# A change to a kernel

A Trainium2 kernel in raw Bass. Each change is traced through the code before it is run; then its result is given, and at the end why.

## The inputs

From the reference program:

~~~python
D_MODEL = 1024
BATCH = 1
SEQ = 256
DEPTH = 4
N_MIXERS = 3
N_META = 16
BLOCK_Q = 128
RMS_EPS = 1e-6
SB_HEADS = 8
SB_HEAD_DIM = D_MODEL // SB_HEADS
SB_SCALE = 1.0 / math.sqrt(SB_HEAD_DIM)
MLA_HEADS = 8
MLA_NOPE_DIM = 128
MLA_ROPE_DIM = 64
MLA_V_DIM = 128
MLA_Q_RANK = 3 * D_MODEL // 8
MLA_KV_RANK = D_MODEL // 4
MLA_SCALE = 1.0 / math.sqrt(MLA_NOPE_DIM + MLA_ROPE_DIM)
ROPE_THETA = 10000.0
RW_HEAD_DIM = 64
RW_HEADS = D_MODEL // RW_HEAD_DIM
RW_DECAY_LORA = 64
RW_A_LORA = 64
RW_GATE_LORA = 160
RW_LN_EPS = 64e-5
D_FF = ((8 * D_MODEL // 3 + 127) // 128) * 128
N_SB = (DEPTH + 2) // 3
N_MLA = (DEPTH + 1) // 3
N_RWKV = DEPTH // 3
kernel_name = 'hybrid_sb_mla_rwkv7_macaron'
_drawn_inputs = setup_inputs
def setup_inputs(seed: int = 0) -> dict:
    key = jax.random.key(seed)
    counter = [0]
    def nxt():
        counter[0] += 1
        return jax.random.fold_in(key, counter[0])
    def nrm(shape, scale):
        return jax.random.normal(nxt(), shape, jnp.float32) * scale
    def gain(shape):
        return 1.0 + nrm(shape, 0.05)
    d = D_MODEL
    mla_in_w = MLA_Q_RANK + MLA_KV_RANK + MLA_ROPE_DIM
    return {
        'x': nrm((BATCH, SEQ, d), 1.0),
        'meta_tokens': nrm((N_META, d), 1.0),
        'norm_gains': gain((DEPTH, 3, 2, d)),
        'ffn_w_in': nrm((DEPTH, 2, d, 2 * D_FF), d ** -0.5),
        'ffn_w_out': nrm((DEPTH, 2, D_FF, d), D_FF ** -0.5),
        'sb_w_in': nrm((N_SB, d, 3 * SB_HEADS * SB_HEAD_DIM), d ** -0.5),
        'sb_w_out': nrm((N_SB, SB_HEADS * SB_HEAD_DIM, d), (SB_HEADS * SB_HEAD_DIM) ** -0.5),
        'mla_w_in': nrm((N_MLA, d, mla_in_w), d ** -0.5),
        'mla_q_norm': gain((N_MLA, MLA_Q_RANK)),
        'mla_kv_norm': gain((N_MLA, MLA_KV_RANK)),
        'mla_w_uq': nrm((N_MLA, MLA_Q_RANK, MLA_HEADS * (MLA_NOPE_DIM + MLA_ROPE_DIM)), MLA_Q_RANK ** -0.5),
        'mla_w_ukv': nrm((N_MLA, MLA_KV_RANK, MLA_HEADS * (MLA_NOPE_DIM + MLA_V_DIM)), MLA_KV_RANK ** -0.5),
        'mla_w_out': nrm((N_MLA, MLA_HEADS * MLA_V_DIM, d), (MLA_HEADS * MLA_V_DIM) ** -0.5),
        'rw_mix': jax.random.uniform(nxt(), (N_RWKV, 6, d), jnp.float32),
        'rw_w_in': nrm((N_RWKV, 3, d, d), d ** -0.5),
        'rw_w0': jax.random.uniform(nxt(), (N_RWKV, d), jnp.float32, -6.0, -1.0),
        'rw_w1': nrm((N_RWKV, d, RW_DECAY_LORA), d ** -0.5),
        'rw_w2': nrm((N_RWKV, RW_DECAY_LORA, d), 0.3 * RW_DECAY_LORA ** -0.5),
        'rw_a0': nrm((N_RWKV, d), 0.1),
        'rw_a1': nrm((N_RWKV, d, RW_A_LORA), d ** -0.5),
        'rw_a2': nrm((N_RWKV, RW_A_LORA, d), 0.3 * RW_A_LORA ** -0.5),
        'rw_g1': nrm((N_RWKV, d, RW_GATE_LORA), d ** -0.5),
        'rw_g2': nrm((N_RWKV, RW_GATE_LORA, d), RW_GATE_LORA ** -0.5),
        'rw_k_k': 0.85 + nrm((N_RWKV, d), 0.05),
        'rw_k_a': gain((N_RWKV, d)),
        'rw_r_k': nrm((N_RWKV, RW_HEADS, RW_HEAD_DIM), 0.1),
        'rw_ln_w': gain((N_RWKV, d)),
        'rw_ln_b': nrm((N_RWKV, d), 0.01),
        'rw_w_out': nrm((N_RWKV, d, d), d ** -0.5),
    }
def setup_inputs(seed=0):
    import zlib
    import numpy as np
    out = dict(_drawn_inputs(seed))
    spreads = {}
    factors = {'rw_w1': 4.462, 'rw_w2': 4.647, 'rw_a0': 2.753, 'rw_ln_b': 8.0}
    for name, (base, spread) in spreads.items():
        noise = np.random.default_rng([zlib.crc32(name.encode()), seed]).standard_normal(out[name].shape)
        drawn = base * np.exp(spread * noise) if base else spread * noise
        out[name] = __import__('jax').numpy.asarray(drawn.astype(out[name].dtype))
    for name, factor in factors.items():
        out[name] = (out[name] * factor).astype(out[name].dtype)
    return out
~~~

## The kernel

This version passes the check below. Parts that the changes do not touch are left out, as marked.

~~~python
from contextlib import ExitStack
import numpy as np
import concourse.bass as bass
from concourse import mybir
from concourse.alu_op_type import AluOpType as ALU
ACT = mybir.ActivationFunctionType
AX = mybir.AxisListType
F32, F32R, BF16 = mybir.dt.float32, mybir.dt.float32r, mybir.dt.bfloat16
P = 128
D = 1024
DT_ = D // P
META, SEQ = 16, 256
L = META + SEQ
# ... lines 14 to 18 left out
RING = 4
CAP = 11
EPS = 1e-6
# ... lines 22 to 28 stand in the diff
TC = 64
LP = 320
# ... lines 31 to 35 left out
class Section:
    def __init__(self, name, start, units, blocks, array, first):
        self.name, self.start, self.units, self.blocks, self.array, self.first = name, start, units, blocks, array, first
        self.iters = units // RING
# ... lines 40 to 62 left out
class Steps:
    def __init__(self, eng, sem):
        self.eng, self.sem, self.n = eng, sem, 0
    def link(self, ins):
        ins.then_inc(self.sem, 1)
        self.n += 1
        self.eng.wait_ge(self.sem, self.n)
def build(nc, A, out, layers):
    secs = sections(plan_of(layers))
    ctx = ExitStack()
    with ctx:
        sb = lambda name, shape, dt=F32: ctx.enter_context(nc.sbuf_tensor(name, shape, dt))
        sem = lambda name: ctx.enter_context(nc.semaphore(name))
# ... lines 76 to 78 left out
        sq = sb("sq", [P, 2, L])
        pend, pad1 = sb("pend", [P, DT_, NCH - 1]), sb("pad1", [P, 1])
        acc, std, rstd = sb("acc", [P, L]), sb("std", [P, L]), sb("rstd", [P, L])
        xr = sb("xr", [P, L])
# ... lines 83 to 87 left out
        ident, ones = consts[:, 0:P], consts[:, P:2 * P]
        ntri, nones = consts[:, 2 * P:3 * P], consts[:, 3 * P:4 * P]
        eps_col, eps4_col, one_col = (consts[:, 7 * P + 16 + k:7 * P + 17 + k] for k in range(3))
        ln_eps_col = consts[:, 7 * P + 19:7 * P + 20]
# ... lines 92 to 95 left out
        bank = [ctx.enter_context(nc.psum_tensor(f"bank{b}", [P, 512], F32)) for b in range(8)]
# ... lines 97 to 99 left out
        with ExitStack() as place:
            ps = lambda name, shape, dt=F32: place.enter_context(nc.sbuf_tensor(name, shape, dt))
            hid_hi, hid_lo = ps("hid_hi", [P, FT, L], F32R), ps("hid_lo", [P, FT, L], F32R)
            gs, up, sg, hid = (ps(n, [P, 2, L]) for n in ("gs", "up", "sg", "hid"))
        with ExitStack() as place:
            ps = lambda name, shape, dt=F32: place.enter_context(nc.sbuf_tensor(name, shape, dt))
            qkv = ps("qkv", [P, 24, L])
            vt = ps("vt", [P, 3, D])
            zraw, zneg, zexp, zln, zsp, prob = (ps(n, [P, 2, CAUSAL]) for n in ("zraw", "zneg", "zexp", "zln", "zsp", "prob"))
        with ExitStack() as place:
            ps = lambda name, shape, dt=F32: place.enter_context(nc.sbuf_tensor(name, shape, dt))
# ... lines 111 to 122 left out
        with ExitStack() as place:
            ps = lambda name, shape, dt=F32: place.enter_context(nc.sbuf_tensor(name, shape, dt))
            before = ps("before", [P, 4 * DT_ * L])
            r_, k_, w_, a_, v_ = (ps(n, [P, DT_, LP]) for n in ("r_", "k_", "w_", "a_", "v_"))
            g_ = ps("g_", [P, DT_, L])
        with ExitStack() as place:
            ps = lambda name, shape, dt=F32: place.enter_context(nc.sbuf_tensor(name, shape, dt))
            xx, lt = ps("xx", [P, DT_, L]), ps("lt", [P, 4, L])
            lr_hi, lr_lo = ps("lr_hi", [P, 4, L], F32R), ps("lr_lo", [P, 4, L], F32R)
        with ExitStack() as place:
            ps = lambda name, shape, dt=F32: place.enter_context(nc.sbuf_tensor(name, shape, dt))
            cs, ex, ex2, ex3 = (ps(n, [P, DT_, L]) for n in ("cs", "ex", "ex2", "ex3"))
        xplace.close()
        with ExitStack() as place:
            ps = lambda name, shape, dt=F32: place.enter_context(nc.sbuf_tensor(name, shape, dt))
# ... lines 138 to 141 left out
            ysq, ystd, yrs = (ps(n, [P, 2, L]) for n in ("ysq", "ystd", "yrs"))
# ... lines 143 to 156 left out
        loaded, consts_loaded = sem("loaded"), sem("consts_loaded")
        raw_arrived = [sem(f"raw_arrived{s}") for s in range(RING)]
        hi_ready, lo_ready = sem("hi_ready"), sem("lo_ready")
# ... lines 160 to 168 stand in the diff
        cbf_ready = sem("cbf_ready")
        z_ready, zraw_ready, zneg_ready, zexp_ready, zln_ready = sem("z_ready"), sem("zraw_ready"), sem("zneg_ready"), sem("zexp_ready"), sem("zln_ready")
        zsp_ready, r_ready = sem("zsp_ready"), sem("r_ready")
        o_ready, ohi_ready = sem("o_ready"), sem("ohi_ready")
        vt_done = sem("vt_done")
        rot_ready = sem("rot_ready")
# ... lines 175 to 181 stand in the diff
        level0_made, tinv0_ready, inv0_ready, aml_ready, tinv_ready = (sem(n) for n in ("level0_made", "tinv0_ready", "inv0_ready", "aml_ready", "tinv_ready"))
        u_done, sa_done, s_done, out_done = (sem(n) for n in ("u_done", "sa_done", "s_done", "out_done"))
        ysq_ready, var_done, yrs_ready, yrs_spread = (sem(n) for n in ("ysq_ready", "var_done", "yrs_ready", "yrs_spread"))
        scaled_gate_ready, offset_made, offset_ready, yg_ready = (sem(n) for n in ("scaled_gate_ready", "offset_made", "offset_ready", "yg_ready"))
        dve_chain = sem("dve_chain")
        stored = sem("stored")
        block = ctx.enter_context(nc.Block())
        def rounds(eng, sec, body, ahead, peel=False):
            if peel:
                body(0, lambda s: ahead(sec, 1, s))
            if sec.iters > 1 + peel:
# ... lines 193 to 202 left out
        uses_at = {}
        @block.tensor
        def _(pe):
# ... lines 206 to 215 left out
            def product(sec, block_of, ready, only=None, each_tile=False, first=None):
# ... lines 217 to 252 left out
                for b, c in firsts.items():
                    uses[b] += c * sec.iters
            def rounds_plain(eng, sec, body, start=0):
                if sec.iters > 1 + start:
                    with eng.Fori(start, sec.iters) as i:
# ... lines 258 to 260 left out
            x_parts, hid_parts = (x_hi, x_lo), (hid_hi, hid_lo)
            def x_ready_first(count=DT_, last_slot=0):
# ... lines 263 to 282 stand in the diff
                        pe.wait_ge(bank_free[s], uses[s] + 1)
# ... lines 284 to 289 stand in the diff
                            nc.tensor.matmul(o, wh, x_lo[:, k, cols()], start=False, stop=False)
# ... lines 291 to 298 stand in the diff
                k = HALF * (s % 2) + j
                return 2 * (s // 2), k, hid_parts, k == 0, k == FT - 1
            def sum_squares(count, b):
                for k in range(count):
                    pe.wait_ge(sq_ready, n["sq"] + 1)
                    nc.tensor.matmul(bank[b][:, 0:L], ones, sq[:, n["sq"] % 2, :], start=(k == 0),
                                     stop=(k == count - 1)).then_inc(sq_free, 1)
                    n["sq"] += 1
            def sum_output(after):
                n["sq"] += DT_
                pe.wait_ge(sq_free, 1 + n["sq"] - n["kept"])
                nc.tensor.matmul(bank[4][:, cols()], ones, acc[:, cols()], start=True, stop=False)
                pe.wait_ge(sq_ready, n["sq"])
                nc.tensor.matmul(bank[4][:, cols()], ones, sq[:, (n["sq"] - 1) % 2, cols()], start=False, stop=True).then_inc(sum_done, 1)
# ... lines 313 to 342 left out
            def stick_breaking(cut):
# ... lines 344 to 384 left out
                n["cut"] = cut
# ... lines 386 to 388 left out
            def latent_attention(cut):
# ... lines 390 to 392 left out
                        return (g // 8) % 4, g % 8, x_parts, g % 8 == 0, g % 8 == 7
                    return thirds
# ... lines 395 to 402 stand in the diff
                        sum_squares(3, 5)
                for i in range(2):
# ... lines 405 to 463 left out
            def time_mixing(cut):
# ... lines 465 to 475 left out
                def head_sums(tiles, first_bank, banks):
                    for k in tiles:
                        b = first_bank + k % banks
                        claim(b)
                        nc.tensor.matmul(bank[b][:, 0:L], bones, ex[:, k, :], start=True, stop=True).then_inc(head_sum, 1)
# ... lines 481 to 619 left out
            def head_outputs_and_projection(sec):
                def outputs(p):
                    claim(2 * p)
                    claim(2 * p + 1)
                    for heads in (((2 * p, 0), (2 * p + 1, 1)), ((2 * p, 1), (2 * p + 1, 0))):
                        for T in range(NCH):
                            width = min(TC, L - TC * T)
# ... lines 627 to 644 left out
                def spread_roots(half):
                    pe.wait_ge(yrs_ready, half + 1)
                    for k in range(4 * half, 4 * half + 4):
                        b = 4 * half + (k + 1) % 4
                        claim(b)
                        nc.tensor.matmul(bank[b][:, 0:L], spread(k), yrs[0:8, half, :], start=True, stop=True).then_inc(yrs_spread, 1)
# ... lines 651 to 688 left out
        def _(sp):
# ... lines 690 to 703 left out
            sp.dma_start(consts[:, :], A["consts"]).then_inc(consts_loaded, 16)
            sp.dma_start(vecs[:, :], A["vecs"]).then_inc(consts_loaded, 16)
            for sec in secs:
# ... lines 707 to 711 left out
                elif sec.iters > start:
# ... lines 713 to 718 left out
            sp.wait_ge(h_ready, DT_ * 3 * len(layers))
            sp.dma_start(out, h[:, :, META:L]).then_inc(stored, 16)
# ... lines 721 to 727 stand in the diff
                u = sec.start + RING * i + s
                act.wait_ge(raw_arrived[s], 16 * (sec.start // RING + i + 1))
                if not first:
                    act.wait_ge(unit_used, u - RING + 1)
                nc.scalar.activation(w_hi[:, s, 0:sec.blocks * P], raw[:, s, 0:sec.blocks * P],
                                     ACT.Copy).then_inc(hi_ready, 1)
# ... lines 734 to 742 stand in the diff
                    square(src, n["sq"] + k, n["sq"] + k)
                n["sq"] += len(tiles)
# ... lines 745 to 751 stand in the diff
                for k in range(k0, k0 + count):
                    n["xf"] += 1
                    act.wait_ge(xf_ready, n["xf"])
                    nc.scalar.activation(x_hi[:, k, :], m[:, k, :], ACT.Copy).then_inc(xhi_ready, 1)
            def residual_norm_in():
                n["h"] += DT_
                norm_in([h[:, k, :] for k in range(DT_)], D, lambda k: act.wait_ge(h_ready, n["h"] - DT_ + k + 1), False)
            def gained(layer, sub, first=False):
                for k in range(DT_):
# ... lines 761 to 763 left out
                    nc.scalar.activation(x_hi[:, k, cols()], h[:, k, cols()], ACT.Copy, scale=gain(layer, sub, 0, k)).then_inc(hg_hi_ready, 1)
                    if not first:
                        nc.scalar.activation(m[:, k, cols()], h[:, k, cols()], ACT.Square).then_inc(hsq_ready, 1)
# ... lines 767 to 783 stand in the diff
                def body(i, ahead):
                    for t in range(per):
                        if two:
                            ahead(2 * t)
                        last = 2 * t + 1 if two else t
                        act.wait_ge(unit_used, sec.start + RING * i + last + 1)
                        square(bank[2 * t if two else t][:, cols()], base + t, base + per * i + t)
                        ahead(last)
                rounds(act, sec, body, split_hi)
                n["sq"] += DT_
            def swiglu():
                sec_in, sec_out = next(take), next(take)
                base, at_start = n["sg"], uses_at[sec_in.name_key]
                def body(i, ahead):
                    first = isinstance(i, int) and i == 0
                    if first:
# ... lines 800 to 802 left out
                        nc.scalar.preload_act_table(ACT.Silu)
                    for f in range(2):
                        act.wait_ge(bank_free[2 * f], at_start[2 * f] + i + 2)
                        act.wait_ge(hid_ready, base + 2 * i + f + 1)
                        nc.scalar.activation(sg[:, f, cols()], gs[:, f, cols()], ACT.Silu).then_inc(sg_ready, 1)
                        if f or not first:
                            ahead(2 * f)
# ... lines 810 to 816 stand in the diff
                act.wait_ge(o_ready, n["head"] + 1)
                nc.scalar.activation(x_hi[:, n["head"] % NH, :], bank[count][:, 0:L], ACT.Copy).then_inc(ohi_ready, 1)
                n["head"] += 1
            def take_values(dst):
                for g in range(0, 6, 2):
                    act.wait_ge(vt_done, n["vt"] + g + 1)
                    nc.scalar.activation(dst[:, g // 2, 0:512], bank[4 + g % 4][:, :], ACT.Copy).then_inc(bank_free[4 + g % 4], 1)
                n["vt"] += 6
            def stick_breaking(cut):
                sec_q, sec_kv, sec_out = next(take), next(take), next(take)
                def body(i, ahead):
                    for s in range(RING):
                        if s == 2 and isinstance(i, int) and i == 0:
                            input_root()
# ... lines 831 to 837 stand in the diff
                    z = hd % 2
                    act.wait_ge(zneg_ready, base + hd + 1)
                    nc.scalar.activation(zexp[:, z, :], zneg[:, z, :], ACT.Exp).then_inc(zexp_ready, 1)
# ... lines 841 to 843 left out
                    nc.scalar.activation(zln[:, z, :], zexp[:, z, :], ACT.Ln, bias=one_col).then_inc(zln_ready, 1)
                softplus_parts(0)
                for hd in range(NH + 1):
                    if hd + 1 < NH:
                        softplus_parts(hd + 1)
                    if hd < NH:
                        act.wait_ge(r_ready, base + hd + 1)
                        if hd >= 2:
                            act.wait_ge(o_ready, n["head"])
                        b = z_banks[hd % 4]
                        nc.scalar.activation(prob[:, hd % 2, :], bank[b][:, 0:CAUSAL], ACT.Exp).then_inc(bank_free[b], 1)
                    if hd >= 1:
# ... lines 856 to 862 stand in the diff
                def body(i, ahead):
                    for s in range(RING):
                        for t in range(per_unit * s, per_unit * s + per_unit):
                            if t % every == 0:
                                act.wait_ge(unit_used, sec.start + s + 1)
                                nc.scalar.activation(dst(t), bank[t % 4][:, 0:L], ACT.Copy).then_inc(bank_free[t % 4], 1)
                        ahead(s)
                rounds(act, sec, body, split_hi)
            def latent_attention(cut):
                s_in, s_uq, s_ukv, sec_out = (next(take) for _ in range(4))
                for i, (sec, at) in enumerate(((s_in, 1), (s_uq, 0))):
# ... lines 874 to 877 left out
                    for t in range(3):
# ... lines 879 to 881 left out
                        if g < 5:
                            act.wait_ge(bank_free[g % 4], uses_at["latents"][g % 4] + g // 4 + 2)
                            square(lat[:, g, :], n["sq"] + g, n["sq"] + g)
                n["sq"] += 5
                finish_norm(3, 384, n["sq"] - 2)
# ... lines 887 to 893 stand in the diff
                    z = hd % 2
                    for g, (dst, src) in enumerate(((pa[:, z, 0:128], bank[4 + z][:, 0:128]),
                                                    (pa[:, z, 128:384], bank[4 + z][:, 128:384]),
                                                    (pb[:, z, :], bank[6 + z][:, 0:384]))):
                        last = nc.scalar.activation(dst, src, ACT.Exp, bias=ntop[:, z, g:g + 1], scale=MLA_SCALE,
# ... lines 899 to 902 left out
                for hd in range(NH):
                    act.wait_ge(pT_done, hd + 1)
                    if hd >= 2:
                        act.wait_ge(o_ready, n["head"])
                    nc.scalar.activation(pT[:, hd % 2, :], bank[hd % 2][:, 0:CAUSAL], ACT.Copy).then_inc(bank_free[hd % 2], 1)
                    if hd + 2 < NH:
                        exps(hd + 2)
# ... lines 910 to 916 stand in the diff
                def parts_of_mix(src, after_unit):
                    act.wait_ge(unit_used, after_unit)
# ... lines 919 to 926 left out
                nc.scalar.preload_act_table_set("sigmoid_and_others")
# ... lines 928 to 938 left out
                def body(i, ahead):
                    for s in range(2):
                        for j in range(DT_):
                            act.wait_ge(tile_done, DT_ * s + j + 1)
                            nc.scalar.activation((w_, a_)[s][:, j, 0:L], bank[j % 4][:, 0:L], ACT.Sigmoid,
                                                 bias=vecs[:, V_W0 + DT_ * s + j:V_W0 + DT_ * s + j + 1]).then_inc(bank_free[j % 4], 1)
# ... lines 945 to 948 left out
                rounds(act, sec2, body, split_hi)
                def kk_squares():
# ... lines 951 to 959 stand in the diff
                def decay_inverse():
                    act.wait_ge(kprime_ready, 1)
                    nc.scalar.activation(ex2[:, :, :], cs[:, :, :], ACT.Exp, scale=-1.0).then_inc(pinv_ready, 1)
                def decay():
                    nc.scalar.activation(cs[:, :, :], cs[:, :, :], ACT.Exp).then_inc(pinc_ready, 1)
                between = {("k", 1, 0): decay_before, ("r", 0, 0): kk_squares, ("r", 0, 1): decay_inverse,
# ... lines 966 to 972 stand in the diff
                                parts_of_mix(following_mix, sec.start + sec.units)
                            act.wait_ge(unit_used, sec.start + RING * i + s + 1)
                            nc.scalar.activation(dst[:, RING * i + s, 0:L], bank[s][:, 0:L], ACT.Copy).then_inc(bank_free[s], 1)
# ... lines 976 to 979 left out
                def evacuate(key, p, done, dst, total=NCH):
                    X, _, _, base = core_at[key, p]
                    for q in range(2):
                        act.wait_ge(done, base + q + 1)
                        nc.scalar.activation(dst(2 * p + q), bank[X + q][:, 0:TC * total], ACT.Copy).then_inc(bank_free[X + q], 1)
# ... lines 985 to 991 left out
                for lv in range(1, LEVELS):
                    width = TC * chunks_of(lv)
# ... lines 994 to 1006 left out
                def squared(k):
                    act.wait_ge(out_done, k + 1)
                    if k >= 2:
                        act.wait_ge(var_done, k - 1)
# ... lines 1011 to 1017 stand in the diff
                for k in range(4):
                    squared(k)
# ... lines 1020 to 1044 left out
        def _(pool):
# ... lines 1046 to 1057 left out
            def add_residual():
                for k in range(DT_):
# ... lines 1060 to 1062 left out
                    nc.gpsimd.tensor_tensor(h[:, k, c], h[:, k, c], m[:, k, c], ALU.add).then_inc(h_ready, 1)
# ... lines 1064 to 1073 left out
            def time_mixing():
# ... lines 1075 to 1106 left out
                for p in range(PAIRS):
# ... lines 1108 to 1114 left out
                    for s in (2 * p, 2 * p + 1):
                        pool.wait_ge(level0_made, s + 1)
                        nc.gpsimd.tensor_tensor(chunks(tinv[:, s, :]), chunks(tinv[:, s, :]), per_chunk(ident64, NCH),
                                                ALU.add).then_inc(tinv0_ready, 1)
                    level_part(1, p)
                    for k in (2 * p, 2 * p + 1):
                        pool.wait_ge(bank_free[k], uses_at["bonus"][k] + 2)
# ... lines 1122 to 1165 left out
        def _(dve):
            steps = Steps(dve, dve_chain)
# ... lines 1168 to 1177 stand in the diff
                dve.wait_ge(hg_hi_ready, n["gained"])
# ... lines 1179 to 1185 stand in the diff
                else:
                    last = nc.vector.tensor_tensor(dst, bank[b][:, cols()], xr[:, cols()], ALU.mult)
                last.then_inc(bank_free[b], 1)
            def norm_in(tiles, gain_of, k0=0):
                inverse_root()
                n["xf"] += len(tiles)
                n["x"] += len(tiles)
                for k, src in enumerate(tiles):
                    nc.vector.scalar_tensor_tensor(m[:, k0 + k, :], src, gain_of(k), rstd[:, :], ALU.mult,
                                                   ALU.mult).then_inc(xf_ready, 1)
            def last_product(sec, layer, sub, then=None):
                two = sec.units == 2 * DT_
                per, base = (2 if two else 4), n["sq"]
                steps.link(nc.vector.memset(acc[:, cols()], 0.0))
                def body(i, ahead):
                    for t in range(per):
                        b = 2 * t if two else t
                        dve.wait_ge(sq_ready, base + per * i + t + 1)
                        nc.vector.tensor_copy(m[:, per * i + t, cols()], bank[b][:, cols()]).then_inc(bank_free[b], 1)
                        if isinstance(i, int) and i == sec.iters - 1 and t == per - 1:
                            continue
                        dve.wait_ge(sq_free, base + per * i + t + 2 - n["kept"])
                        nc.vector.tensor_tensor(acc[:, cols()], acc[:, cols()], sq[:, (base + t) % 2, cols()], ALU.add).then_inc(sq_free, 1)
# ... lines 1209 to 1215 stand in the diff
                    if then and k >= LAG:
                        low_part(*then, k - LAG)
# ... lines 1218 to 1221 left out
            def swiglu(layer, sub, then):
                sec_in, sec_out = next(take), next(take)
                base, at_start = n["sg"], uses_at[sec_in.name_key]
                def body(i, ahead):
                    for f in range(2):
# ... lines 1227 to 1233 left out
                        nc.vector.tensor_tensor(hid[:, f, cols()], sg[:, f, cols()], up[:, f, cols()], ALU.mult).then_inc(hid_made, 1)
                        dve.wait_ge(hid_made, k + 1)
                        nc.vector.tensor_copy(hid_hi[:, 2 * i + f, cols()], hid[:, f, cols()]).then_inc(hhi_made, 1)
# ... lines 1237 to 1242 left out
            def take_o(b):
                dve.wait_ge(ohi_ready, n["head"] + 1)
# ... lines 1245 to 1247 left out
            def take_values(dst):
                for g in range(1, 6, 2):
                    dve.wait_ge(vt_done, n["vt"] + g + 1)
                    nc.vector.tensor_copy(dst[:, g // 2, 512:1024], bank[4 + g % 4][:, :]).then_inc(bank_free[4 + g % 4], 1)
                n["vt"] += 6
            def stick_breaking(layer):
                sec_q, sec_kv, sec_out = next(take), next(take), next(take)
                cut = last_cut(layer)
# ... lines 1256 to 1266 left out
                def softplus(hd):
# ... lines 1268 to 1280 left out
                    nc.vector.scalar_tensor_tensor(zsp[:, z, :], zraw[:, z, :], 0.0, zln[:, z, :], ALU.max,
                                                   ALU.add).then_inc(zsp_ready, 1)
# ... lines 1283 to 1291 left out
            def take_tiles(sec, per_unit, dst):
                for t in range(1, RING * per_unit, 2):
                    dve.wait_ge(unit_used, sec.start + t // per_unit + 1)
                    nc.vector.tensor_copy(dst(t), bank[t % 4][:, 0:L]).then_inc(bank_free[t % 4], 1)
            def latent_attention(layer):
                s_in, s_uq, s_ukv, sec_out = (next(take) for _ in range(4))
                for hd in range(NH):
                    half = slice(64, 128) if hd % 2 == 0 else slice(0, 64)
# ... lines 1300 to 1347 left out
            def mix_tile(k, which, dst):
                dve.wait_ge(xx_ready, k + 1)
                nc.vector.scalar_tensor_tensor(dst[:, k, 0:L], xx[:, k, :], vecs[:, V_MIX + DT_ * which + k:V_MIX + DT_ * which + k + 1],
                                               m[:, k, :], ALU.mult, ALU.add).then_inc(xm_ready, 1)
            def time_mixing(layer):
# ... lines 1353 to 1356 left out
                for step in range(DT_ + 2):
# ... lines 1358 to 1360 left out
                    if 1 <= step <= DT_:
                        k = step - 1
                        dve.wait_ge(xf_ready, n["xf"] + k + 1)
# ... lines 1364 to 1379 left out
                def written(after):
                    for b in range(4):
                        dve.wait_ge(bank_free[b], uses_at[after][b] + 1)
# ... lines 1383 to 1397 left out
                nc.vector.scalar_tensor_tensor(k_[:, :, 0:L], ex2[:, :, :], 1.0, k_[:, :, 0:L], ALU.add,
                                               ALU.mult).then_inc(kprime_ready, 1)
                for k in range(DT_):
                    b = 4 + k % 4
                    dve.wait_ge(head_sum, k + 1)
                    nc.vector.tensor_scalar_max(ex[:, k, :], bank[b][:, 0:L], 1e-24 / 64).then_inc(bank_free[b], 1)
                dve.wait_ge(bank_free[7], uses_at["kk"][7] + 3)
# ... lines 1405 to 1411 stand in the diff
                for k in range(DT_):
                    last = nc.vector.scalar_tensor_tensor(ex[:, k, :], r_[:, k, 0:L], one(V_RK + k), k_[:, k, 0:L], ALU.mult, ALU.mult)
# ... lines 1414 to 1416 left out
                steps.link(nc.vector.scalar_tensor_tensor(w_[:, :, 0:L], m[:, :, :], -1.0, ex3[:, :, :], ALU.mult, ALU.mult))
                steps.link(nc.vector.tensor_tensor(a_[:, :, 0:L], a_[:, :, 0:L], m[:, :, :], ALU.mult))
# ... lines 1419 to 1428 left out
                for k in range(DT_):
                    dve.wait_ge(head_sum, DT_ + k + 1)
# ... lines 1431 to 1457 left out
            def inverse_steps():
                for lv in range(1, LEVELS):
                    width = TC * chunks_of(lv)
                    for p in range(PAIRS):
                        X, first, second, base = core_at[("Z", lv), p]
                        for q in range(2):
                            s = 2 * p + q
                            dve.wait_ge(z_done, base + q + 1)
                            nc.vector.tensor_tensor(inv[:, s, 0:width], inv[:, s, 0:width], bank[X + q][:, 0:width],
                                                    ALU.add).then_inc(bank_free[X + q], 1)
# ... lines 1468 to 1474 left out
            def chain():
                two = lambda b: bank[b][:, 0:P].rearrange("p (s v) -> p s v", s=2)
                for c in range(NCH):
                    if c:
                        for H in range(2):
                            for odd in range(2):
                                dve.wait_ge(u_done, 4 * (c - 1) + 2 * H + odd + 1)
                                nc.vector.tensor_tensor(u_[:, 4 * H + odd:4 * H + 4:2, :], two(2 * H + odd), akv[:, 4 * H + odd:4 * H + 4:2, TC * c:TC * c + TC],
                                                        ALU.add).then_inc(bank_free[2 * H + odd], 1)
                    if c == NCH - 1:
                        break
                    for H in range(2):
                        for odd in range(2):
                            dve.wait_ge(s_done, 4 * c + 2 * H + odd + 1)
                            nc.vector.tensor_tensor(states[:, 4 * H + odd:4 * H + 4:2, TC * (c + 1):TC * (c + 1) + TC], two(4 + 2 * H + odd),
                                                    pend[:, 4 * H + odd:4 * H + 4:2, c:c + 1].broadcast_to([P, 2, TC]),
                                                    ALU.mult).then_inc(bank_free[4 + 2 * H + odd], 1)
            def head_norm():
                def scaled(k):
# ... lines 1494 to 1503 stand in the diff
                    nc.vector.tensor_tensor(v_[:, k, 0:L], v_[:, k, 0:L], bank[b][:, 0:L], ALU.mult).then_inc(bank_free[b], 1)
                    return b, uses_at["ln"][b] + (4 if k % 4 == 3 else 3)
                def finished_tile(k, made):
                    dve.wait_ge(bank_free[made[0]], made[1])
                    dve.wait_ge(offset_ready, k + 1)
# ... lines 1509 to 1515 stand in the diff
                for half in range(2):
                    for k in range(4 * half, 4 * half + 4):
# ... lines 1518 to 1525 stand in the diff
                if at == 0:
                    for k in range(DT_):
                        low_part(layer, 0, k)
                    dve.wait_ge(consts_loaded, 32)
# ... lines 1530 to 1563 left out
    cols = [np.eye(P), np.ones((P, P)), np.where(i >= j, -1.0, 0.0), -np.ones((P, P)),
            np.where(j <= i, 0, neg), np.where((j >= 112) & (j <= i), 0, neg), np.where(i < j, 0, neg),
            tail, small, np.cos(ang), np.sin(ang), rot]
# ... lines 1567 to 1569 left out
    cols = [np.where(p // 64 == q // 64, 1.0 / 64, 0), np.broadcast_to((np.arange(L) % TC != 0)[None, :], (P, L))]
# ... lines 1571 to 1629 left out
~~~

## The check

Each version is built for the chip and then run in the instruction-level simulator with its race detector on. The run must end, and the outputs must be finite and agree with the reference within bounds. A version can fail by a data race, a semaphore race, a deadlock, NaN or inf, wrong values, a read of memory that it has not written, or a refusal by the build. The simulator fills memory that was never written with NaN and refuses most reads of bytes that still belong to an earlier tile.

## Change 1, to the kernel above

~~~diff
--- before.py
+++ after.py
@@ -22,7 +22,8 @@
 LN_EPS = 64e-5
 V_MIX, V_W0, V_KK, V_KA, V_RK, V_LNW, V_LNB = 5, 53, 69, 77, 85, 93, 101
 LAG = 3
-FILL = 25
+HSUM_AT = 4
+FILL = 17
 NCH, LEVELS = 5, 6
 PAIRS = 4
 NEG = -1e30
@@ -160,9 +161,9 @@
         unit_used = sem("unit_used")
         bank_free = [sem(f"bank_free{b}") for b in range(8)]
         sg_ready, hid_made, hhi_made, hid_ready = sem("sg_ready"), sem("hid_made"), sem("hhi_made"), sem("hid_ready")
-        hg_hi_ready, hsq_ready, hsum_done = (sem(n) for n in ("hg_hi_ready", "hsq_ready", "hsum_done"))
+        hg_hi_ready, hsq_ready, hacc_ready, hsum_done = (sem(n) for n in ("hg_hi_ready", "hsq_ready", "hacc_ready", "hsum_done"))
         sq_ready, sq_free = sem("sq_ready"), sem("sq_free")
-        sum_done, std_ready = sem("sum_done"), sem("std_ready")
+        sum_done, log_ready, rstd_ready = sem("sum_done"), sem("log_ready"), sem("rstd_ready")
         apply_ready, h_ready = sem("apply_ready"), sem("h_ready")
         xf_ready, xhi_ready, x_ready = sem("xf_ready"), sem("xhi_ready"), sem("x_ready")
         kkraw_ready, tile_done = sem("kkraw_ready"), sem("tile_done")
@@ -175,7 +176,7 @@
         zq_ready, ntop_ready, exp_ready, p_ready, pT_done = (sem(n) for n in ("zq_ready", "ntop_ready", "exp_ready", "p_ready", "pT_done"))
         xx_ready, xm_ready, lt_ready, lhi_ready = sem("xx_ready"), sem("xm_ready"), sem("lt_ready"), sem("lhi_ready")
         rwc_loaded, kprime_ready = sem("rwc_loaded"), sem("kprime_ready")
-        kksq_ready, kkmax_ready, kkroot_ready, head_sum = (sem(n) for n in ("kksq_ready", "kkmax_ready", "kkroot_ready", "head_sum"))
+        kksq_ready, kkmax_ready, kklog_ready, kkroot_ready, head_sum = (sem(n) for n in ("kksq_ready", "kkmax_ready", "kklog_ready", "kkroot_ready", "head_sum"))
         csprev_ready, pprev_ready, pinv_ready, pinc_ready = (sem(n) for n in ("csprev_ready", "pprev_ready", "pinv_ready", "pinc_ready"))
         bonus_ready, ops_ready = sem("bonus_ready"), sem("ops_ready")
         tok_done, gram_done, akv_done, y_done, z_done = (sem(n) for n in ("tok_done", "gram_done", "akv_done", "y_done", "z_done"))
@@ -263,20 +264,17 @@
                 base = n["x"]
                 n["x"] += count
                 return lambda s, k: pe.wait_ge(x_ready, base + k + 1) if s <= last_slot else None
-            def input_sum(k, cut=None):
-                if n["hsum"] == 0:
-                    pe.wait_ge(consts_loaded, 32)
+            def input_sum(cut=None):
                 n["hsum"] += 1
                 if cut is None:
                     cut = n["cut"]
-                pe.wait_ge(hsq_ready, n["hsum"])
-                last = nc.tensor.matmul(bank[5][:, cut:L], ones, m[:, k, cut:L], start=k == 0, stop=k == DT_ - 1)
-                if k == DT_ - 1:
-                    last.then_inc(hsum_done, 1)
+                if n["hsum"] == 1:
+                    pe.wait_ge(consts_loaded, 32)
+                pe.wait_ge(hacc_ready, n["hsum"])
+                nc.tensor.matmul(bank[5][:, cut:L], ones, acc[:, cut:L], start=True, stop=True).then_inc(hsum_done, 1)
             def first_round(sec, behind_norm=True, sum_cut=None):
                 base = n["x"]
                 n["x"] += DT_
-                summing = (2 if n["hsum"] == 0 else 0) if behind_norm else None
                 for pair in ((0, 1), (2, 3)):
                     for s in pair:
                         pe.wait_ge(lo_ready, sec.start + s + 1)
@@ -284,6 +282,8 @@
                     for k in range(DT_):
                         if pair[0] == 0:
                             pe.wait_ge(x_ready, base + k + 1)
+                        elif k == HSUM_AT and behind_norm:
+                            input_sum(sum_cut)
                         for s in pair:
                             o, wh, wl = bank[s][:, cols()], w_hi[:, s, P * k:P * k + P], w_lo[:, s, P * k:P * k + P]
                             nc.tensor.matmul(o, wh, x_hi[:, k, cols()], start=(k == 0), stop=False)
@@ -291,8 +291,6 @@
                             last = nc.tensor.matmul(o, wl, x_hi[:, k, cols()], start=False, stop=(k == DT_ - 1))
                             if k == DT_ - 1:
                                 last.then_inc(unit_used, 1)
-                        if pair[0] == summing:
-                            input_sum(k, sum_cut)
             def whole(s, j):
                 return s, j, x_parts, j == 0, j == 7
             def halves(s, j):
@@ -395,8 +393,8 @@
                 sec, ready = next(take), x_ready_first(last_slot=1)
                 uses_at["latents"] = list(uses)
                 def ready_or_sum(s, k):
-                    if s == 0 and k or (s, k) in ((1, 6), (1, 7), (1, 0)):
-                        input_sum((k - 1) % DT_)
+                    if (s, k) == (3, 2):
+                        input_sum()
                     ready(s, k)
                 def squares_between(s, k):
                     if (s, k) == (1, 6):
@@ -721,7 +719,7 @@
             sp.wait_ge(stored, 16)
         @block.scalar
         def _(act):
-            n = dict(sq=0, sg=0, norm=0, xf=0, h=0, hid=0, head=0, mhead=0, vt=0, hsum=0, kept=0, cut=0)
+            n = dict(sq=0, sg=0, norm=0, xf=0, h=0, hid=0, head=0, mhead=0, vt=0, hsum=0, log=0, kept=0, cut=0)
             cols = lambda: slice(n["cut"], L)
             take = iter(secs)
             def split_hi(sec, i, s, first=False):
@@ -734,9 +732,12 @@
             def square(src, k, at):
                 act.wait_ge(sq_free, at + 1 - n["kept"])
                 nc.scalar.activation(sq[:, k % 2, cols()], src, ACT.Square).then_inc(sq_ready, 1)
-            def root(b, width, doubled=False):
-                nc.scalar.activation(std[:, cols()], bank[b][:, cols()], ACT.Sqrt, bias=eps4_col if doubled else eps_col,
-                                     scale=(4.0 if doubled else 1.0) / width).then_inc(std_ready, 1)
+            def inverse_root(dst, b, width, doubled=False):
+                n["log"] += 1
+                nc.scalar.activation(std[:, cols()], bank[b][:, cols()], ACT.Ln, bias=eps4_col if doubled else eps_col,
+                                     scale=(4.0 if doubled else 1.0) / width).then_inc(log_ready, 1)
+                act.wait_ge(log_ready, n["log"])
+                nc.scalar.activation(dst[:, cols()], std[:, cols()], ACT.Exp, scale=-0.5).then_inc(rstd_ready, 1)
             def norm_in(tiles, width, wait_tile, parts=True):
                 for k, src in enumerate(tiles):
                     wait_tile(k)
@@ -745,7 +746,7 @@
                 finish_norm(len(tiles), width, n["sq"], parts=parts)
             def finish_norm(count, width, squares, k0=0, b=5, parts=True):
                 act.wait_ge(sq_free, 2 + squares - n["kept"])
-                root(b, width)
+                inverse_root(rstd, b, width)
                 if not parts:
                     n["xf"] += count
                     return
@@ -767,17 +768,16 @@
                 if first:
                     split_hi(secs[0], 0, 2, first=True)
                     split_hi(secs[0], 0, 3, first=True)
-                    for k in range(DT_):
-                        nc.scalar.activation(m[:, k, cols()], h[:, k, cols()], ACT.Square).then_inc(hsq_ready, 1)
+                    nc.scalar.activation(m[:, :, cols()], h[:, :, cols()], ACT.Square).then_inc(hsq_ready, DT_)
             def input_root():
                 n["hsum"] += 1
                 act.wait_ge(hsum_done, n["hsum"])
-                root(5, D)
+                inverse_root(xr, 5, D)
             def norm_out(half):
                 n["norm"] += 1
                 act.wait_ge(sum_done, n["norm"])
                 n["kept"] += 1
-                root(4, D, half)
+                inverse_root(bank[4], 4, D, half)
             def squares_of(sec):
                 two = sec.units == 2 * DT_
                 per, base = (2, n["sq"]) if two else (4, n["sq"])
@@ -810,7 +810,7 @@
                             ahead(2 * f + 1)
                 rounds(act, sec_in, body, split_hi, peel=True)
                 n["sg"] += FT
-                nc.scalar.preload_act_table(ACT.Sqrt)
+                nc.scalar.preload_act_table_set("natural_log_exp_and_others")
                 squares_of(sec_out)
                 norm_out(True)
             def take_o(count):
@@ -831,7 +831,6 @@
                         ahead(s)
                 rounds(act, sec_q, body, split_hi, peel=True)
                 rounds(act, sec_kv, lambda i, ahead: [ahead(s) for s in range(RING)], split_hi)
-                nc.scalar.preload_act_table_set("natural_log_exp_and_others")
                 take_values(vt)
                 base = n["mhead"]
                 def softplus_parts(hd):
@@ -856,7 +855,6 @@
                         take_o(6 + (hd - 1) % 2)
                 n["mhead"] += NH
                 n["cut"] = cut
-                nc.scalar.preload_act_table(ACT.Sqrt)
                 squares_of(sec_out)
                 norm_out(False)
             def take_tiles(sec, per_unit, dst, every=2):
@@ -887,7 +885,6 @@
                 finish_norm(2, 256, n["sq"], 3, 4)
                 take_tiles(s_uq, 3, lambda t: mq[:, t, :] if t < NH else qr[:, t - NH, :])
                 take_tiles(s_ukv, 4, lambda t: mk[:, t, :] if t < NH else mv[:, t - NH, :], every=1)
-                nc.scalar.preload_act_table(ACT.Exp)
                 take_values(mvt)
                 def exps(hd):
                     act.wait_ge(ntop_ready, hd + 1)
@@ -910,7 +907,6 @@
                     if hd:
                         take_o(2 + (hd - 1) % 2)
                 take_o(2 + (NH - 1) % 2)
-                nc.scalar.preload_act_table(ACT.Sqrt)
                 squares_of(sec_out)
                 norm_out(False)
             def time_mixing(cut):
@@ -951,9 +947,10 @@
                     act.wait_ge(kkraw_ready, 1)
                     nc.scalar.activation(ex[:, :, :], m[:, :, :], ACT.Square).then_inc(kksq_ready, 1)
                 def kk_roots():
-                    nc.scalar.preload_act_table(ACT.Sqrt)
                     act.wait_ge(kkmax_ready, 1)
-                    nc.scalar.activation(ex[:, :, :], ex[:, :, :], ACT.Sqrt, scale=64.0).then_inc(kkroot_ready, 1)
+                    nc.scalar.activation(ex[:, :, :], ex[:, :, :], ACT.Ln, scale=64.0).then_inc(kklog_ready, 1)
+                    act.wait_ge(kklog_ready, 1)
+                    nc.scalar.activation(ex[:, :, :], ex[:, :, :], ACT.Exp, scale=-0.5).then_inc(kkroot_ready, 1)
                 def decay_before():
                     act.wait_ge(csprev_ready, 1)
                     nc.scalar.activation(ex3[:, :, :], ex3[:, :, :], ACT.Exp).then_inc(pprev_ready, 1)
@@ -966,7 +963,7 @@
                            ("r", 0, 2): decay, ("r", 0, 3): kk_roots}
                 for sec, dst, following_mix in ((sec_k, k_, r_), (sec_r, r_, v_), (sec_v, v_, None)):
                     if sec is sec_k:
-                        nc.scalar.preload_act_table(ACT.Exp)
+                        nc.scalar.preload_act_table_set("natural_log_exp_and_others")
                     def body(i, ahead):
                         for s in range(RING):
                             if i == 1 and s == 3 and following_mix is not None:
@@ -1011,7 +1008,9 @@
                     nc.scalar.activation(ysq[:, k % 2, :], bank[k][:, 0:L], ACT.Square).then_inc(ysq_ready, 1)
                 def head_roots(half):
                     act.wait_ge(var_done, 4 * half + 4)
-                    nc.scalar.activation(ystd[0:8, half, :], bank[4 * half][0:8, 0:L], ACT.Sqrt, bias=ln_eps_col[0:8, :]).then_inc(bank_free[4 * half], 1)
+                    nc.scalar.activation(ystd[0:8, half, :], bank[4 * half][0:8, 0:L], ACT.Ln, bias=ln_eps_col[0:8, :]).then_inc(bank_free[4 * half], 1)
+                    act.wait_ge(bank_free[4 * half], uses_at["ln"][4 * half] + 3)
+                    nc.scalar.activation(yrs[0:8, half, :], ystd[0:8, half, :], ACT.Exp, scale=-0.5).then_inc(yrs_ready, 1)
                 def high_part(k):
                     act.wait_ge(yg_ready, k + 1)
                     nc.scalar.activation(x_hi[:, k, :], m[:, k, :], ACT.Copy).then_inc(xhi_ready, 1)
@@ -1168,10 +1167,9 @@
             n = dict(sq=0, sg=0, std=0, head=0, mhead=0, vt=0, xf=0, x=0, gained=0, hsq=0, kept=0, cut=0)
             cols = lambda: slice(n["cut"], L)
             take = iter(secs)
-            def inverse_root(dst=rstd):
+            def inverse_root():
                 n["std"] += 1
-                dve.wait_ge(std_ready, n["std"])
-                steps.link(nc.vector.reciprocal(dst[:, cols()], std[:, cols()]))
+                dve.wait_ge(rstd_ready, n["std"])
             def low_part(layer, sub, k):
                 n["gained"] += 1
                 n["x"] += 1
@@ -1179,7 +1177,12 @@
                 nc.vector.scalar_tensor_tensor(x_lo[:, k, cols()], h[:, k, cols()], gain(layer, sub, 0, k), x_hi[:, k, cols()], ALU.mult,
                                                ALU.subtract).then_inc(x_ready, 1)
             def input_norm():
-                inverse_root(xr)
+                n["hsq"] += DT_
+                dve.wait_ge(hsq_ready, n["hsq"])
+                steps.link(nc.vector.tensor_tensor(m[:, 0:4, cols()], m[:, 0:4, cols()], m[:, 4:8, cols()], ALU.add))
+                steps.link(nc.vector.tensor_tensor(m[:, 0:2, cols()], m[:, 0:2, cols()], m[:, 2:4, cols()], ALU.add))
+                nc.vector.tensor_tensor(acc[:, cols()], m[:, 0, cols()], m[:, 1, cols()], ALU.add).then_inc(hacc_ready, 1)
+                inverse_root()
             def normed(dst, b, ins_scale=None):
                 if ins_scale:
                     last = nc.vector.scalar_tensor_tensor(dst, bank[b][:, cols()], ins_scale, xr[:, cols()], ALU.mult, ALU.mult)
@@ -1209,7 +1212,7 @@
                 rounds(dve, sec, body, lambda *a: None)
                 n["sq"] += DT_
                 n["kept"] += 1
-                inverse_root(bank[4])
+                inverse_root()
                 for k in range(DT_):
                     nc.vector.scalar_tensor_tensor(m[:, k, cols()], m[:, k, cols()], gain(layer, sub, 1, k), bank[4][:, cols()], ALU.mult,
                                                    ALU.mult).then_inc(apply_ready, 1)
@@ -1405,7 +1408,6 @@
                 steps.link(nc.vector.memset(pad1[:, :], 0.0))
                 nc.vector.memset(pad1[:, :], 0.0).then_inc(kkmax_ready, 1)
                 dve.wait_ge(kkroot_ready, 1)
-                steps.link(nc.vector.reciprocal(ex[:, :, :], ex[:, :, :]))
                 steps.link(nc.vector.tensor_tensor(m[:, :, :], m[:, :, :], ex[:, :, :], ALU.mult))
                 written(sec_v.name_key)
                 dve.wait_ge(kprime_ready, 1)
@@ -1494,10 +1496,6 @@
                     dve.wait_ge(ysq_ready, k + 1)
                     dve.wait_ge(scaled_gate_ready, k + 1)
                     nc.vector.tensor_tensor(v_[:, k, 0:L], bank[k][:, 0:L], g_[:, k, :], ALU.mult).then_inc(bank_free[k], 1)
-                def inverse_roots(half):
-                    b = 4 * half
-                    dve.wait_ge(bank_free[b], uses_at["ln"][b] + 3)
-                    nc.vector.reciprocal(yrs[0:8, half, :], ystd[0:8, half, :]).then_inc(yrs_ready, 1)
                 def normed_tile(k):
                     b = 4 * (k // 4) + (k + 1) % 4
                     dve.wait_ge(yrs_spread, k + 1)
@@ -1509,7 +1507,6 @@
                     nc.vector.tensor_tensor(m[:, k, :], v_[:, k, 0:L], m[:, k, :], ALU.add).then_inc(yg_ready, 1)
                 for k in range(4):
                     scaled(k)
-                inverse_roots(0)
                 for k in range(4, 8):
                     scaled(k)
                 made = {}
@@ -1518,8 +1515,6 @@
                         made[k] = normed_tile(k)
                         if k % 4:
                             finished_tile(k - 1, made[k - 1])
-                    if half == 0:
-                        inverse_roots(1)
                     finished_tile(4 * half + 3, made[4 * half + 3])
             dve.wait_ge(loaded, 32)
             for at, layer in enumerate(layers):
~~~

### Trace

1. Diff, in order.
 - Constants: `FILL` 25→17, new `HSUM_AT = 4`.
 - Semaphores: `hacc_ready`, `log_ready`, `rstd_ready` and `kklog_ready` added, `std_ready` gone.
 - PE: `input_sum` becomes one matmul of `acc` into bank 5. It is issued at pair (2,3), k=4 in `first_round`, and at (3,2) in the latents.
 - ACT: `root` becomes `inverse_root`, Ln into `std` then Exp(-0.5) into `xr`, `rstd` or `bank[4]`. The first squares are one instruction adding 8 to `hsq_ready`. Table preloads move.
 - ACT: `kk_roots` and `head_roots` become Ln/Exp.
 - DVE: reciprocals go; `input_norm` adds eight `m` tiles into `acc`.

2. Arithmetic. Ln(x·s+b) followed by Exp(-0.5·) is 1/sqrt(x·s+b). For `doubled`, s=4/1024 with `eps4_col` gives half of the plain root, as before. For kk, the floor 1e-24/64 times 64 is 1e-24, whose Ln is about -55.3, and Exp(27.6) is about 1e12, finite. For the head norm, Ln of variance plus 64e-5 is finite. The Trainium skill's page "ScalarE: Activation LUTs" measures up to 165 ULP for exp, about 2e-5 relative. No large error follows. Exp and Ln share one named set there.

3. Tables. Does any Ln or Exp run without its set? The first FFN reaches `input_root` with no printed preload, as Sqrt did. The same page says a back-end pass puts a load before each activation that needs one. After Silu the new `preload_act_table_set("natural_log_exp_and_others")` precedes `norm_out`. The kk code follows the same preload at `sec is sec_k`. The removed preloads before MLA's Exp leave the combined set, which has Exp.

4. Eight tiles into `acc`. `n["hsq"] += DT_` gives waits of 8, 16, and so on. ACT adds 1 per k in `gained`, and the first call adds 8 at once, also total 8. The first link computes m[0:4]+m[4:8], the second m[0:2]+m[2:4], then m0+m1 into `acc`. That is 4, 2 and 1 sums, so all eight are covered. Each step waits through `steps.link` before the next reads. `hacc_ready` rises by 1, and PE waits for `n["hsum"]`=1, 2, and so on, which match one to one.

5. Is `then_inc(hsq_ready, DT_)` legal? The skill's overview lists compute semaphores as incremented by 1, against 16 for DMA. That phrasing leaves an increment of 8 open to doubt. No printed builder check refuses it, and no other printed compute instruction uses more than 1. This stays a risk, not a shown fault.

6. Overwriting `acc`. The earlier reader is `sum_output`, whose matmul on `acc` precedes the one that raises `sum_done`. MATMULs complete in program order. ACT waits for `sum_done`, Exp raises `rstd_ready`, and DVE waits for that in `last_product`. So a later `input_norm` writes after that read. In the other direction, `last_product` memsets `acc` after `input_norm`'s `rstd_ready` wait, which follows `hsum_done`, hence PE's read. Both are ordered.

7. `m`. PE no longer reads it for the input sum. ACT writes squares and DVE reads them after `hsq_ready`. The next `gained` follows DVE's `apply_ready`, the pool add and `h_ready`. The wait inside `gained` is left out, but the squares read `h` just as before.

8. `rstd` and `xr` now have ACT as writer, as `std` already had. `std`: Ln writes, Exp waits for `log_ready` equal to `n["log"]`, counted at each call outside loops. `rstd` in the latents: the first `finish_norm` has parts, so ACT waits for `xf_ready` of 3 tiles, and DVE's reads of `rstd` are finished before the second Exp. `xr`: before writing it ACT waits for `hsum_done`, which follows `hacc_ready`, which DVE raises after its earlier reads of `xr`, with linked waits between. Closed.

9. `bank[4]` is written by ACT's Exp. ScalarE may write PSUM with fp32. The Ln read of bank 4 completes before the Exp, by `log_ready`. DVE reads bank 4 only after `rstd_ready`; before that `last_product` reads banks 0 to 3 and SBUF. The scalar_tensor_tensor has one PSUM tensor input. The bits do not matter, since the next sum has `start=True`.

10. Counts of `rstd_ready`: one per `input_root`, `norm_out` and `finish_norm` on ACT. On DVE one wait per `input_norm`, `last_product` and `norm_in`, and one in `time_mixing`, in the order that `std_ready` had.

11. Deadlock at `first_round`. Pair (0,1) finishes k=0..7 and raises `unit_used` twice. Pair (2,3) issues k=0..3, then waits for `hacc_ready`. ACT in `stick_breaking` does slots 0 and 1, which need two units only, then `input_root` at s=2. The squares were issued earlier in `gained`. DVE's `low_part` calls precede, and pair (0,1) waited for all eight `x_ready`. The call site of `input_norm` is left out; a wait there on unit 3 or 4 would lock, but nothing printed shows one. In the first layer `gained` splits slots 2 and 3 before squaring, so `lo_ready` can reach 4 without PE.

12. Latents. Does (3,2) occur exactly once? The old tests, s=0 with k=1.. and (1,6), (1,7), (1,0), make eight calls if a slot holds 6 blocks: slot 0 g=0..5, slot 1 g=6..11. Then slot 2 is g=12..17 and slot 3 g=18..23, whose k is 2..7. So (3,2) is g=18, once in the first round. The old pairs too would recur in a second trip, so the callback belongs to the first round. Tile 2 goes to bank 2, with no reuse of banks 0 to 3 before g=32, so PE reaches it without ACT's root. The ACT lines 874-877 are left out.

13. Bank 5. The sum now lands later than before, outside the first FFN, still ahead of ACT's `input_root`. `sum_squares(3,5)` needs ACT squares issued after that root, so bank 5 is not overwritten under the Ln.

14. Column cuts. PE reads `acc[:, cut:L]`; DVE fills `cols()`. ACT's squares and root use its own `cols()`, which PE's `cut` already had to match. DVE's `cols()` already had to match ACT's for the old `xr` reciprocal.

15. kk. DVE's multiply waits for `kkroot_ready`, raised by Exp, which waits for `kklog_ready`. `ex` then holds the inverse. The removed reciprocal had no other wait.

16. Head norm. Ln reads bank 4·half and raises its `bank_free`; ACT waits for `uses_at["ln"]`+3, the value DVE used. Bank 0's fourth count comes only with tile 3's spread, which needs `yrs_ready`, so +3 cannot be met early. `yrs` shares bytes with older buffers; `var_done` follows squares of `out_done` tiles, after the chain. PE's `yrs_ready` waits of half+1 match two increments. DVE loses only waits it no longer needs.

17. `FILL`: its use is left out. The smaller count fits removing per-tile sums and touches no printed count.

18. Weighing. No certain fault appears. The riskiest new access is DVE's write of `acc` read by PE, closed by `pe.wait_ge(hacc_ready, n["hsum"])` and, for reuse, `dve.wait_ge(rstd_ready, n["std"])`. Remaining doubt lies in the increment of 8 and the unseen position of `input_norm`. The forecast is a pass.

Verdict before the run: it passes the check (chance of passing: 80 in 100).

### Result

The version failed with a data race.

~~~text
RaceCondition: Single-core race (core 0)
READ(m) without proper synchronization with prior op WRITE(m) which is DVE instruction #970, but this READ is only synchronized with DVE instructions through #969.
Prior Instruction I-16274 : DVE TensorCopy wait:S[sq_ready]>=61 out=[dt.float32@m_set+1904:[[2176, 128], [1, 272]]] in=[dt.float32@bank2_set:[[512, 128], [1, 272]]]  update:S[bank_free2]++1
Current Instruction I-16283 : DVE TensorScalarPtr out=[dt.float32@m_set+1904:[[2176, 128], [1, 272]]] in=[dt.float32@m_set+1904:[[2176, 128], [1, 272]], dt.float32@gains_set+111:[[192, 128], [1, 1]], dt.float32@bank4_set:[[512, 128], [1, 272]]] op0=AluOpType.mult reverse0=False op1=AluOpType.mult reverse1=False apply_transpose=False is_tensor_scalar_addr=False is_scalar_tensor_tensor=True is_tensor_tensor_scan=False negate_second_output=False  update:S[apply_ready]++1
~~~

## Trying a fix

In `last_product`, the final `tensor_copy` writes tile 7 of `m` (offset 1904 = 7·272) from bank 2 as DVE instruction #970. The current instruction, the `scalar_tensor_tensor` raising `apply_ready`, reads that tile but is synchronized only through #969. The last trip ends in `continue`, so no `sq_free` increment follows the copy, and its `bank_free2` increment is not awaited by DVE. Before, `inverse_root(bank[4])` put `steps.link(nc.vector.reciprocal(...))` between them, and its chain wait covered the copy. The change left only the wait for `rstd_ready`, raised by ACT. A repair must supply a linked DVE instruction after the copy. Inside `inverse_root` it also restores this ordering for `norm_in` and any left-out caller. The kk and head-norm reciprocals left other synchronizing chains in place.

~~~diff
--- before.py
+++ after.py
@@ -1171,4 +1171,5 @@
                 n["std"] += 1
                 dve.wait_ge(rstd_ready, n["std"])
+                steps.link(nc.vector.memset(pad1[:, :], 0.0))
             def low_part(layer, sub, k):
                 n["gained"] += 1
~~~

The linked memset stands after copy #970, where the reciprocal stood, so the chain wait orders every later read of `m` after the copy. `pad1` already exists and nothing printed reads it; its writes are ordered by links and by `kkmax_ready` to `kkroot_ready`. No space or cross-engine count changes. The risk is a second fault hidden behind this one, in left-out lines around `input_norm`, the head norm or the new ACT accesses. A pass is likely. Chance of passing: 83 in 100.

The patched version passed the check.

The pass bears out the cause. The linked `memset` gives real ordering, though the patched version was not run on a chip. It adds more order than needed: `input_norm`, where `hacc_ready` already leads to `rstd_ready`, gets a link too. "A repair must supply a linked DVE instruction" is too strong: a DVE wait for the copy's own `bank_free` increment would do. No part of the change is lost.

## Why change 1 failed

The rule is the one that the message reports: a read needs a wait or an explicit drain that covers the earlier write, also when both run on VectorE. Before the change, the linked reciprocal's wait on `dve_chain` protected these lines.

On trn2, the Trainium skill's VectorE page measured stale same-engine reads back to back, but one intervening DVE op removed them. Seven multiplies (k = 0 to 6) intervene here, so harm is unlikely by that measurement.

The trace in hindsight. No step visited the tile-7 copy against the multiply that reads it. Step 10 only counted: "On DVE one wait per `input_norm`, `last_product` and `norm_in`". Step 9 checked bank 4 and step 6 `acc`. None asked what else the removed `steps.link` had covered, so step 18's "No certain fault appears" was false. Tracing `rstd_ready` back through `pe.wait_ge(sq_free, 1 + n["sq"] - n["kept"])`, together with the printed `continue`, would have shown that the last copy was outside the chain.

Step 15's "The removed reciprocal had no other wait" is loose: its `steps.link` was itself a wait. The linked `pad1` memset before `kkmax_ready` still covers the earlier `m` writes there.

Step 5's doubt about `then_inc(hsq_ready, DT_)` is no fault in this check: the patched version keeps it and passes.

To carry over. When an instruction is removed or moves to another engine and its linked self-wait goes with it, list the earlier writes on the old engine that the wait also covered and that later instructions there still use. Then trace the replacement semaphore back to see whether its chain, or another remaining wait, includes the last of them.
